# A change to a kernel

A Trainium2 kernel in raw Bass. Each change is traced through the code before it is run; then its result is given, and at the end why.

## The inputs

From the reference program:

~~~python
D_MODEL = 1024
BATCH = 1
SEQ = 512
DEPTH = 1
HEAD_DIM = 64
N_HEADS_A = 4
N_HEADS_C = 4
N_HEADS_D = 4
CONV_CH = 4 * HEAD_DIM
CONV_K = 3
MIX_WIDTH = (N_HEADS_A + N_HEADS_C + N_HEADS_D) * HEAD_DIM + CONV_CH
N_GROUPS = MIX_WIDTH // HEAD_DIM
BLOCK = 128
CMP_LEN = 32
CMP_STRIDE = 16
CMP_HIDDEN = 256
SEL_BLOCK = 64
N_SELECT = 16
NSA_WINDOW = 512
N_NSA_BRANCH = 3
DILATED_CONFIGS = ((128, 1), (512, 4), (2048, 16))
D_FF = -(-(8 * D_MODEL) // (3 * 256)) * 256
A_COLS = N_HEADS_A * HEAD_DIM + 6 * HEAD_DIM + N_NSA_BRANCH * N_HEADS_A
IN_COLS = A_COLS + 3 * CONV_CH + 3 * N_HEADS_C * HEAD_DIM + 3 * N_HEADS_D * HEAD_DIM
NEG_INF = -1e30
FORCE_SCORE = 1e6
RMS_EPS = 1e-6
DEPTH_2 = 4
N_MIXERS = 4
N_A = (DEPTH_2 + 3) // 4
N_B = (DEPTH_2 + 2) // 4
N_C = (DEPTH_2 + 1) // 4
N_D = DEPTH_2 // 4
A_HEADS = 4
A_DV = D_MODEL // A_HEADS
A_DK = A_DV // 2
A_CHUNK = 64
A_IN = 2 * A_HEADS * A_DK + 2 * A_HEADS * A_DV + 2 * A_HEADS
B_HEAD_DIM = 64
B_WINDOW = 128
def setup_inputs(seed=0):
    out = dict(first_inputs(seed))
    for name, value in second_inputs(seed + 1).items():
        if name != "x":
            out[name + "_2"] = value
    return out
def setup_inputs(seed=0):
    import zlib
    import numpy as np
    out = dict(_drawn_inputs(seed))
    spreads = {}
    factors = {'g_q_nsa': 8.0,
     'g_k_cmp': 8.0,
     'g_k_slc': 8.0,
     'g_k_win': 8.0,
     'pe_k_cmp': 6.171,
     'g_q_dil': 8.0,
     'g_k_dil': 6.82,
     'g_out': 3.294,
     'g_ffn': 4.542,
     'ada_b_2': 5.364,
     'mlstm_norm_2': 64.0,
     'swa_sinks_2': 8.0,
     'hgrn_lower_bounds_2': 5.836,
     'hgrn_norm_2': 8.0,
     'diff_norm_2': 31.824}
    for name, (base, spread) in spreads.items():
        noise = np.random.default_rng([zlib.crc32(name.encode()), seed]).standard_normal(out[name].shape)
        drawn = base * np.exp(spread * noise) if base else spread * noise
        out[name] = jnp.asarray(drawn.astype(out[name].dtype))
    for name, factor in factors.items():
        out[name] = (out[name] * factor).astype(out[name].dtype)
    return out
~~~

## The kernel

This version passes the check below. Parts that the changes do not touch are left out, as marked.

~~~python
from collections import namedtuple
from contextlib import ExitStack, contextmanager
import numpy as np
import concourse.bass as bass
import concourse.mybir as mybir
F32 = mybir.dt.float32
F32R = mybir.dt.float32r
I32 = mybir.dt.int32
ACT = mybir.ActivationFunctionType
ALU = mybir.AluOpType
AX_X = mybir.AxisListType.X
P = 128
S = 512
D = 1024
DT = D // P
# ... lines 16 to 18 left out
TT = S // P
SLOT = 8 * P
RING = 4
# ... lines 22 to 32 left out
LAM_INIT = [0.8 - 0.6 * float(np.exp(-0.3 * i)) for i in range(LAYERS)]
# ... lines 34 to 37 left out
W_IN_COLS = np.cumsum([0, 256, 64, 64, 64, 64, 64, 64, 12, 256, 256, 256, 256, 256, 256, 256, 256, 256])
# ... lines 39 to 55 left out
def _columns():
    at = 0
    for name, width in [("g_mix", 8), ("g_ffn", 8), ("g_out", 8), ("g_q_nsa", 1), ("g_k_slc", 1), ("g_k_win", 1),
                        ("g_k_cmp", 1), ("g_q_dil", 1), ("g_k_dil", 1), ("conv_w", 6), ("pe", 32), ("gate_w", 96),
                        ("b_gate", 12), ("w2", 256), ("c", 8), ("ada_b", 192), ("ln_g", 64), ("ln_b", 64),
                        ("mlstm_gw", 64), ("mlstm_b", 2), ("mlstm_norm", 8), ("sinks", 16), ("lower", 32),
                        ("hgrn_norm", 8), ("diff_norm", 1), ("diff_lambda", 256)]:
        COLS[name] = (at, width)
# ... lines 64 to 70 stand in the diff
    p, f = np.arange(P)[:, None], np.arange(P)[None, :]
# ... lines 72 to 78 stand in the diff
    logmult = np.where((dist >= 0) & (mult > 0), np.log(np.maximum(mult, 1)) / SCALE, NEG)
    big = np.concatenate([dist, causal, logmult], 1).astype(np.float32)
    layer = np.zeros((5, P, LAYER_CONST), np.float32)
    t = np.arange(TT)[:, None] * P
    dc = (p[:, :, None] + t[None]) - (np.arange(NCMP) * CMP_STRIDE + CMP_LEN - 1)[None, None, :]
# ... lines 84 to 86 left out
    layer[0, :, 248:372] = np.where(dc >= 0, 0.0, NEG)
    layer[0, :, 384:512] = p >= f
    layer[0, :, 512:640] = p < f
    layer[0, :, 640:768] = np.where(p < f, 0.0, NEG)
# ... lines 91 to 94 left out
    layer[1, :, 512:640] = np.where(p <= f, 0.0, -NEG)
    rope = np.zeros((P, P), np.float32)
# ... lines 97 to 100 left out
    inv = np.zeros((P, 1), np.float32)
    for b in (0, HD):
        for j in range(16):
            inv[b + j, 0] = np.float32(ROPE_THETA) ** np.float32(-(j % 8) * 2.0 / 16)
    band = (P + p) - np.arange(2 * P)[None, :]
    for at in (2, 4):
        layer[at, :, 0:128] = rope
        layer[at, :, 128:129] = inv
    layer[2, :, 256:512] = np.where((band >= 0) & (band < 128), 0.0, NEG)
# ... lines 110 to 134 left out
def wait(eng, semaphore, value):
    if not isinstance(value, int) or value > 0:
        eng.wait_ge(semaphore, value)
# ... lines 138 to 140 left out
        tiles, values = IN_PROJ[part]
        n += len(tiles) + len(values) + (8 if part == "first" else 0) + DT + 2 * FT + 3 * DT
    return n
def program(nc, xT, wstream, ada, cols, kept, bigc, layerc, pos, yT, parts):
    slots_total = stream_length(parts)
    ctx = ExitStack()
    with ctx:
        base = 16512
        top = [0]
        def place(name, shape, dt, at=None):
            size = int(np.prod(shape[1:]))
# ... lines 152 to 167 left out
        kp = place("kept", [P, sum(KEPT.values())], F32)
# ... lines 169 to 177 left out
        sq = [place(f"sq{r}", [P, S], F32, big + 20480 + r * S) for r in range(2)]
        rt = [place(f"rt{r}", [P, S], F32, big + 21504 + r * S) for r in range(2)]
# ... lines 180 to 186 left out
        for name, at in (("first", s1), ("late", big + 13312)):
# ... lines 188 to 191 left out
        bias = place("bias", [P, 4, S], F32, s1 + 3104)
# ... lines 193 to 202 left out
        ml_v = place("ml_v", [P, TT, D], F32, big + 16 * S)
# ... lines 204 to 214 left out
        hg_v = place("hg_v", [P, TT, D], F32, big + 24 * S)
# ... lines 216 to 221 left out
        df_v = place("df_v", [P, TT, D], F32, big + 16 * S)
        bank = [ctx.enter_context(nc.psum_tensor(f"bank{b}", [P, S], F32)) for b in range(8)]
        def kept_at(name):
            at = 0
            for k, w in KEPT.items():
                if k == name:
# ... lines 228 to 234 stand in the diff
        dist, causal, logmult = tables[:, 0, :], tables[:, 1, :], tables[:, 2, :]
        gates = small[:, 0:48]
        kcmp = small[:, 48:80]
        vcmp = small[0:32, 80:144]
        att_min = [small[:, 144 + r:145 + r] for r in range(2)]
# ... lines 240 to 245 left out
        hid_cmp = place("hid_cmp", [P, 4, 32], F32, s1 + 5648)
        hid_pre = place("hid_pre", [P, 4, 32], F32, s1 + 5776)
        ml_w = small[:, 0:16]
        lb = small[:, 0:8]
        one_lb = small[:, 8:16]
# ... lines 251 to 257 stand in the diff
                 "st_scores", "st_scaled", "st_log", "st_keep", "st_suffix", "st_arg", "st_attn", "st_pv", "st_out",
                 "rope_ready", "rope_mm", "rope_out", "rope_ang", "ml_gate", "ml_pre", "ml_log", "ml_rows",
                 "ml_turn", "ml_w", "ml_floor", "ml_floor_kept", "ml_spread", "ml_diag", "ml_exp", "ml_a", "ml_den", "ml_num", "ml_out", "ml_sig",
                 "hg_lb", "hg_lbe", "hg_sig", "hg_dec", "hg_log", "hg_diff", "hg_e", "hg_qk", "hg_mm", "hg_put",
                 "hg_pv", "hg_out", "hg_gate", "hg_zero", "lam_in", "lam_exp", "lam_done", "stored",
                 "act_chain", "dve_chain"]
        sm = namedtuple("Semaphores", names)(*[ctx.enter_context(nc.semaphore(name)) for name in names])
# ... lines 265 to 268 left out
        def job(q, k, width, bias_ap, values, **more):
            return dict(q=q, k=k, w=width, bias=bias_ap, v=values, sink=None, vis=None, gate=None, first=True,
                        last=True, dv=HD, row=0, dest=None) | more
        def nsa_jobs():
            jobs = []
            for hd in range(NSA_HEADS):
                b = HD * (hd % 2)
                for i in range(TT):
# ... lines 277 to 279 left out
                    tok = dict(bias_ap=bias[:, hd, S - w:S])
# ... lines 281 to 289 left out
        def dil_jobs():
            jobs = []
            for hd in range(4):
                for i in range(TT):
                    q, w = half(6 + hd // 2, hd)[:, i * P:(i + 1) * P], (i + 1) * P
                    jobs.append(job(q, half(17 + hd // 2, hd)[:, 0:w], w, bias[:, hd, S - w:S],
# ... lines 296 to 322 left out
        def item(src, mat, scale, gain, out, mul=None):
            return dict(src=src, mat=mat, scale=scale, gain=gain, out=out, mul=mul)
        halves32 = block64[:, 48:80]
# ... lines 326 to 337 left out
        def out_norms(part):
            if part == "first":
                return [item([proj[:, t, :]], halves32, 1.0, [col("g_out", t)], [[proj[:, t, :]]]) for t in range(DT)]
            if part == 0:
                return [item([proj[:, 2 * g + e, :] for e in range(2)], ones[:, 0:32], 1 / 256,
# ... lines 343 to 345 left out
            if part == 2:
                return [item([proj[:, t, :]], ones[:, 0:32], 1 / P, [col("hgrn_norm", t)], [[proj[:, t, :]]],
                             [proj[:, 16 + t, :]]) for t in range(DT)]
            if part == 3:
                return [item([proj[:, t, :]], ones[:, 0:32], 1 / P, [lam_w[:, 5:6]], [[proj[:, t, :]]]) for t in range(DT)]
# ... lines 351 to 361 left out
        def _(sp):
# ... lines 363 to 423 left out
            else:
                sp.wait_ge(sm.ln_x, 2 * DT * (len(parts) - 1))
# ... lines 426 to 428 left out
        def _(pool):
# ... lines 430 to 441 left out
            def hgrn():
# ... lines 443 to 447 left out
                for hd in range(8):
                    for at in range(9):
                        m, i, b = hd * 10 + at, hd * 9 + at, LV[at]
                        pool.wait_ge(sm.hg_e, i + 1)
                        wait(pool, sm.hg_mm, m - 2)
# ... lines 453 to 461 left out
                def link(ins):
                    nonlocal steps
                    steps += 1
                    ins.then_inc(sm.conv_step, 1)
                    pool.wait_ge(sm.conv_step, steps)
# ... lines 467 to 492 left out
        def _(pe):
            n = Counts()
            mm, turn = nc.tensor.matmul, nc.tensor.transpose
            def slot_products(k, i, step, pairs, first, last):
                pe.wait_ge(sm.lo_done, k + 1 + step * i)
                r = k % RING
                for at, (out, w, hi, lo) in enumerate(pairs):
                    begin, end = first and w == 0, last and w == len(pairs) - 1
                    mm(out, w_hi[r][:, at, :], hi, start=first and at == 0, stop=False)
                    mm(out, w_hi[r][:, at, :], lo, start=False, stop=False)
                    op = mm(out, w_lo[r][:, at, :], hi, start=False, stop=last and at == len(pairs) - 1)
# ... lines 504 to 530 left out
            def value_slot(k, mt, s, i=0, step=0):
                pe.wait_ge(sm.lo_done, k + 1 + step * i)
                hi, lo = (w[k % RING][:, :, :].rearrange("p (c t) m -> p c (t m)", c=2) for w in (w_hi, w_lo))
                for t in range(TT):
# ... lines 535 to 537 left out
                    for c in range(2):
                        d = 2 * s + c
                        mm(out, h_hi[:, d, tok], hi[:, c, :], start=d == 0, stop=False)
                        mm(out, h_hi[:, d, tok], lo[:, c, :], start=False, stop=False)
                        op = mm(out, h_lo[:, d, tok], hi[:, c, :], start=False, stop=d == DT - 1)
                op.then_inc(sm.slot_used, 1)
            def value_tile(k, mt, between):
# ... lines 545 to 547 left out
                for t in range(TT):
                    out, tok = bank[mt % 4][:, t * P:(t + 1) * P], slice(t * P, (t + 1) * P)
                    for c in range(DT):
                        mm(out, h_hi[:, c, tok], w_hi[r][:, c, :], start=c == 0, stop=False)
                        mm(out, h_hi[:, c, tok], w_lo[r][:, c, :], start=False, stop=False)
                        op = mm(out, h_lo[:, c, tok], w_hi[r][:, c, :], start=False, stop=c == DT - 1)
# ... lines 554 to 569 left out
            def early_chunk(c):
                k, mt = n["slot"], n["mt"]
                pe.wait_ge(sm.part_lo, n["part"] + c + 1)
                for q in range(EARLY):
                    if c == 0:
                        wait(pe, sm.lin_free, mt + q - 3)
                        pe.wait_ge(sm.lo_done, k + q + 1)
                    r, out = (k + q) % RING, bank[(mt + q) % 4][:, :]
                    mm(out, w_hi[r][:, c, :], h_hi[:, c, :], start=c == 0, stop=False)
                    mm(out, w_hi[r][:, c, :], h_lo[:, c, :], start=False, stop=False)
                    op = mm(out, w_lo[r][:, c, :], h_hi[:, c, :], start=False, stop=c == DT - 1)
# ... lines 581 to 602 left out
            def sum_x(part_sum):
                def add(c, mt):
                    if c == DT - 2:
                        n.add(ln=1)
                        pe.wait_ge(sm.ln_part, n["ln"])
                        mm(bank[5][:, :], ones, part_sum[:, :], start=True, stop=False)
                    if c == DT - 1:
                        pe.wait_ge(sm.lin_free, mt + DT)
                        mm(bank[5][:, :], ones, x[:, c, :], start=False, stop=True).then_inc(sm.ln_mean, 1)
                return add
# ... lines 613 to 626 stand in the diff
            def group_sum(items, t):
                it = items[t]
                for u in range(len(it["src"])):
                    n.add(gt=1)
                    pe.wait_ge(sm.g_sq, n["gt"])
                    rows, at = it["src"][u].shape[0], 32 * (t % 4)
                    mm(bank[6 + t // 4][at:at + 32, :], it["mat"], sq[(n["gt"] - 1) % 2][0:rows, :], start=u == 0,
                       stop=u == len(it["src"]) - 1).then_inc(sm.g_sum, 1)
            def group_spread(part, t, outs):
                at, q = 32 * (t % 4), t // 4
                pe.wait_ge(sm.g_inv, n["gq"] + q + 1)
                wait(pe, sm.g_out, n["gn"] + t - len(outs) + 1)
                mm(bank[outs[t % len(outs)]][:, :], spread_rows(part)[at:at + 32, :], rt[q][at:at + 32, :], start=True,
                   stop=True).then_inc(sm.g_spread, 1)
# ... lines 641 to 653 left out
            def attention(jobs, bufs):
                a, g = n["att"], n["att_g"]
                for step in range(len(jobs) + 3):
                    if step < len(jobs):
                        j, it = step, jobs[step]
                        wait(pe, sm.att_ready, a + j - 1)
                        mm(bank[j % 2][:, 0:it["w"]], it["q"], it["k"], start=True,
                           stop=True).then_inc(sm.att_scores, 1)
                    if 2 <= step <= len(jobs) + 1:
                        j, it = step - 2, jobs[step - 2]
                        pe.wait_ge(sm.att_normed, a + j + 1)
                        wait(pe, sm.att_copied, a + j - 1)
                        at = 0
                        for t, (_, keys) in enumerate(it["v"]):
                            op = turn(bank[2 + j % 2][0:keys, t * P:(t + 1) * P], bufs["p"][j % 2][:, at:at + keys],
                                      ident)
                            at += keys
                        op.then_inc(sm.att_turned, 1)
                    if step >= 3:
                        j, it = step - 3, jobs[step - 3]
                        pe.wait_ge(sm.att_copied, a + j + 1)
                        if it["first"]:
                            g += 1
                            wait(pe, sm.att_out, g - 4)
                        out = bank[4 + g % 4][it["row"]:it["row"] + it["dv"], 0:P]
                        for t, (v, keys) in enumerate(it["v"]):
                            op = mm(out, v, bufs["pt"][j % 2][0:keys, t * P:(t + 1) * P],
# ... lines 681 to 683 left out
            def first_values():
# ... lines 685 to 687 left out
                for s, kind in enumerate(VALUES_AND_BLOCKS):
# ... lines 689 to 699 left out
                    if s == 0:
                        for b, tile in ((0, 9), (1, 10)):
                            for t in range(TT):
                                op = turn(bank[7][:, (b * TT + t) * HD:(b * TT + t + 1) * HD],
                                          proj[HD:P, tile, t * P:(t + 1) * P], ident[HD:P, HD:P])
# ... lines 705 to 719 left out
                for m in range(2):
                    op = mm(bank[4][0:HD, 0:32], w2[0][:, m, :], hid_cmp[:, m, :], start=m == 0, stop=m == 1)
                for m in range(2):
                    op = mm(bank[5][0:32, 128:128 + HD], hid_cmp[:, 2 + m, :], w2[1][:, m, :], start=m == 0, stop=m == 1)
                op.then_inc(sm.cmp_mm, 1)
                pe.wait_ge(sm.cmp_sq, 1)
                mm(bank[4][0:HD, 64:96], block64[0:HD, 0:HD], hid_pre[0:HD, 0, :], start=True,
# ... lines 727 to 733 left out
            def stick_breaking():
                suffix, every = lc[:, 384:512], ones
                pe.wait_ge(sm.att_out, n["att_g"])
                for h0 in (0, 2):
                    for e in range(2):
                        hd = h0 + e
                        q, k = half(4 + hd // 2, hd), half(15 + hd // 2, hd)
                        wait(pe, sm.st_out, hd - 1)
                        for j in range(TT):
                            op = mm(bank[4 * e + j][:, 0:CW[j]], k[:, j * P:(j + 1) * P], q[:, j * P:S], start=True,
                                    stop=True)
                        op.then_inc(sm.st_scores, 1)
                    for e in range(2):
                        pe.wait_ge(sm.st_keep, h0 + e + 1)
                        for j in range(TT):
                            for jj in range(j, TT):
                                op = mm(bank[4 * e + j][:, P * (jj - j):CW[j]], suffix if jj == j else every,
                                        st_l[e][:, CO[jj]:CO[jj] + CW[jj]], start=jj == j, stop=jj == TT - 1)
                        op.then_inc(sm.st_suffix, 1)
                    for e in range(2):
                        hd, b = h0 + e, HD * e
                        pe.wait_ge(sm.st_attn, hd + 1)
                        for j in range(TT):
                            op = mm(bank[4 * e][b:b + HD, j * P:S], first_v[:, j, hd * HD:(hd + 1) * HD],
                                    st_z[e][:, CO[j]:CO[j] + CW[j]], start=j == 0, stop=j == TT - 1)
                        op.then_inc(sm.st_pv, 1)
            def turned_halves(t):
                wait(pe, sm.rope_out, n["rope"] - 1)
                mm(bank[4 + n["rope"] % 2][:, :], lc[:, 0:128], proj[:, t, :], start=True,
                   stop=True).then_inc(sm.rope_mm, 1)
                n.add(rope=1)
            def mlstm_gates():
                gw = col("mlstm_gw", 0, 64).rearrange("p (c g) -> p c g", c=DT)
                for g in range(2):
                    for c in range(DT):
                        op = mm(bank[6 + g][0:4, :], gw[:, c, 4 * g:4 * g + 4], h_tmp[:, c, :], start=c == 0,
                                stop=c == DT - 1)
                op.then_inc(sm.ml_gate, 1)
            def mlstm():
                pe.wait_ge(sm.ml_rows, 1)
                for t in range(TT):
                    op = turn(bank[0][:, 4 * t:4 * t + 4], ml_r[0:4, 4, t * P:(t + 1) * P], ident[0:4, 0:4])
                op.then_inc(sm.ml_turn, 1)
                pe.wait_ge(sm.ml_w, 1)
                for hd in range(4):
                    op = mm(bank[(1, 6, 7, 2)[hd]][:, :], lc[0:4, hd * P:(hd + 1) * P], ml_r[0:4, 6, :], start=True, stop=True)
                op.then_inc(sm.ml_floor, 1)
                pe.wait_ge(sm.ml_floor_kept, 1)
                def scores(hd):
                    q, k = proj[:, 2 * hd, :], proj[:, 2 * hd + 1, :]
                    wait(pe, sm.ml_a, hd)
                    mm(bank[0][:, :], lc[0:4, hd * P:(hd + 1) * P], ml_r[0:4, 5, :], start=True, stop=True)
                    for j in range(TT):
                        op = mm(bank[2 + j][:, 0:CW[j]], k[:, j * P:(j + 1) * P], q[:, j * P:S], start=True, stop=True)
                    op.then_inc(sm.ml_spread, 1)
                scores(0)
                for hd in range(4):
# ... lines 791 to 794 left out
                    wait(pe, sm.ml_out, hd)
                    for j in range(TT):
                        op = mm(bank[6][:, j * P:S], ones, a[:, CO[j]:CO[j] + CW[j]], start=j == 0, stop=j == TT - 1)
                    op.then_inc(sm.ml_den, 1)
                    for e in range(2):
                        for j in range(TT):
                            op = mm(bank[7 if e else 1][:, j * P:S], ml_v[:, j, hd * 256 + e * P:hd * 256 + (e + 1) * P],
                                    a[:, CO[j]:CO[j] + CW[j]], start=j == 0, stop=j == TT - 1)
                    op.then_inc(sm.ml_num, 1)
            def hgrn():
                def values(hd):
                    pe.wait_ge(sm.hg_put, hd * 10 + 10)
                    wait(pe, sm.hg_out, hd - 1)
                    for j in range(TT):
                        op = mm(bank[6 + hd % 2][:, j * P:S], hg_v[:, j, hd * P:(hd + 1) * P],
                                hg_p[hd % 2][:, j, 0:CW[j]], start=j == 0, stop=j == TT - 1)
                    op.then_inc(sm.hg_pv, 1)
                for hd in range(8):
                    for at, b in enumerate(LV + [0]):
                        m = hd * 10 + at
                        pe.wait_ge(sm.hg_qk, m + 1)
                        wait(pe, sm.hg_put, m - 2)
                        kk = hg_t[m % 3][:, :] if b else hg_k[:, hd, :]
                        qq = hg_q[m % 3][:, :] if b else proj[:, hd, :]
                        if b == 256:
                            for j in range(2):
                                op = mm(bank[j][:, 0:256], kk[:, j * P:(j + 1) * P], qq[:, 256:S], start=True, stop=True)
                        elif b == 128:
                            for j in (0, 2):
                                op = mm(bank[2][:, j * 64:j * 64 + P], kk[:, j * P:(j + 1) * P],
                                        qq[:, (j + 1) * P:(j + 2) * P], start=True, stop=True)
                        else:
                            for j in range(TT):
                                op = mm(bank[3 + m % 3][:, j * P:(j + 1) * P], kk[:, j * P:(j + 1) * P],
# ... lines 829 to 833 left out
            def ffn(with_ada, sums):
                early_tiles()
                k, mt, a = n["slot"], n["mt"], n["ada"]
                def ada_sums(g, i):
# ... lines 838 to 840 left out
                    for j in range(8):
                        op = mm(bank[7][:, j:j + 1], ada_acc[:, j * P:(j + 1) * P], ones[:, 0:1], start=True, stop=True)
# ... lines 843 to 855 left out
            for at, part in enumerate(parts):
                tiles, values = IN_PROJ[part]
                n.add(lc=2 if part == "first" else 1)
                if part == "first":
                    mean_squares()
                early_tiles()
                if part == "first":
                    gw = col("gate_w", 0, 96).rearrange("p (c g) -> p c g", c=DT)
                    for t in range(TT):
                        for c in range(DT):
                            op = mm(bank[6][:, t * 12:(t + 1) * 12], h_tmp[:, c, t * P:(t + 1) * P], gw[:, c, :],
# ... lines 867 to 907 left out
                if part != "first":
                    mean_squares()
                ffn(at + 1 < len(parts), None if part == "first" else sum_x(sum_down))
                if part != "first":
                    mean_squares()
        @block.scalar
        def _(act):
            n = Counts()
            fn = nc.scalar.activation
            def link(ins):
                n.add(act_chain=1)
                ins.then_inc(sm.act_chain, 1)
                act.wait_ge(sm.act_chain, n["act_chain"])
            def split(t, i=0, step=0):
                if not isinstance(i, int) or t < slots_total:
# ... lines 923 to 925 left out
                    fn(w_hi[t % RING][:, :, :], raw[t % RING][:, :, :], ACT.Copy).then_inc(sm.hi_done, 1)
            def split_ahead(count):
# ... lines 928 to 934 left out
                full = (count - done) // RING
                if k + LEAD + count > slots_total:
                    full = 0
                if full:
                    with loop(act, full) as i:
                        for q in range(RING):
                            split(k + done + q + LEAD, i, RING)
                for q in range(done + full * RING, count):
                    split(k + q + LEAD)
            def mean_squares(eps, ready):
                for c in range(DT):
                    ready(c)
                    wait(act, sm.n_sum, n["sq"] + c - 1)
# ... lines 948 to 954 stand in the diff
                for c in range(DT + 1):
                    if normed and c < DT:
                        add_bias(c)
                    if c:
                        act.wait_ge(sm.h_ready, n["h"] + c)
                        high(c - 1, h_tmp[:, c - 1, :])
                        if scaled:
# ... lines 962 to 968 stand in the diff
                fn(x[:, c, :], x[:, c, :], ACT.Identity,
                   bias=col("ln_b", n["ln_at"] * 8 + c)).then_inc(sm.ln_x, 1)
            def group_squares(items, t):
                for src in items[t]["src"]:
                    wait(act, sm.g_sum, n["gt"] - 1)
                    fn(sq[n["gt"] % 2][0:src.shape[0], :], src, ACT.Square).then_inc(sm.g_sq, 1)
                    n.add(gt=1)
            def group_root(items, q):
                it, per = items[4 * q], len(items[0]["src"])
                n.add(gr=4 * per)
                act.wait_ge(sm.g_sum, n["gr"])
                fn(rt[q][:, :], bank[6 + q][:, :], ACT.Sqrt, bias=eps6, scale=it["scale"]).then_inc(sm.g_root, 1)
# ... lines 981 to 992 left out
            def attention(jobs, bufs):
                a = n["att"]
                for step in range(len(jobs) + 1):
                    if step < len(jobs):
# ... lines 997 to 999 left out
                        wait(act, sm.att_turned, a + j - 1)
                        fn(bufs["p"][j % 2][:, 0:w], bufs["s"][j % 2][:, 0:w], ACT.Exp, bias=att_min[j % 2],
                           scale=-1.0, accum_out=att_sum[j % 2]).then_inc(sm.att_exp, 1)
                    if step >= 1:
                        j, it = step - 1, jobs[step - 1]
                        act.wait_ge(sm.att_turned, a + j + 1)
                        wait(act, sm.att_pv, a + j - 1)
                        r, w = it["v"][0][1], len(it["v"]) * P
                        fn(bufs["pt"][j % 2][0:r, 0:w], bank[2 + j % 2][0:r, 0:w], ACT.Copy).then_inc(sm.att_copied, 1)
                n.add(att=len(jobs))
            def first_projections():
# ... lines 1011 to 1013 left out
                for kv in range(2):
                    fn(blk_hi[:, kv, :, :], blk[:, kv, :, :], ACT.Copy).then_inc(sm.blk_hi_done, 1)
# ... lines 1016 to 1024 left out
                fn(hid_cmp[:, :, :].rearrange("p a n -> p (a n)"), bank[5][:, 0:128],
                   ACT.Gelu_apprx_tanh).then_inc(sm.cmp_act, 1)
                act.wait_ge(sm.cmp_mm, 1)
                fn(hid_pre[0:HD, 0, :], bank[4][0:HD, 0:32], ACT.Square).then_inc(sm.cmp_sq, 1)
                act.wait_ge(sm.cmp_mm, 2)
                fn(hid_pre[0:HD, 1, :], bank[4][0:HD, 64:96], ACT.Sqrt, bias=eps6[0:HD, :]).then_inc(sm.cmp_root, 1)
            def first_mixer():
# ... lines 1032 to 1034 left out
                for h0 in (0, 2):
                    for e in range(2):
                        z, s = st_z[e], st_e[e]
                        act.wait_ge(sm.st_scores, h0 + e + 1)
                        wait(act, sm.st_pv, h0 + e - 1)
                        for j in range(TT):
                            op = fn(z[:, CO[j]:CO[j] + CW[j]], bank[4 * e + j][:, 0:CW[j]], ACT.Copy, scale=SCALE)
                        link(op)
                        link(fn(s[:, :], z[:, :], ACT.Abs))
                        link(fn(s[:, :], s[:, :], ACT.Exp, scale=-1.0))
                        fn(s[:, :], s[:, :], ACT.Ln, bias=1.0).then_inc(sm.st_log, 1)
                    for e in range(2):
                        act.wait_ge(sm.st_arg, h0 + e + 1)
                        fn(st_z[e][:, :], st_e[e][:, :], ACT.Exp).then_inc(sm.st_attn, 1)
                attention(dil_jobs(), AT["first"])
            def rope_tables():
                n.add(rt=1)
                for f in range(2):
                    act.wait_ge(sm.rope_ang, 2 * n["rt"] - 1 + f)
                    fn(rope_cs[:, 1 - f, :], rope_t[f][:, :], ACT.Sin).then_inc(sm.rope_ready, 1)
            def mlstm_gates():
# ... lines 1056 to 1058 left out
                link(fn(ml_r[0:4, 2, :], ml_r[0:4, 1, :], ACT.Abs))
                link(fn(ml_r[0:4, 2, :], ml_r[0:4, 2, :], ACT.Exp, scale=-1.0))
                fn(ml_r[0:4, 2, :], ml_r[0:4, 2, :], ACT.Ln, bias=1.0).then_inc(sm.ml_log, 1)
                split_ahead(8)
                act.wait_ge(sm.ml_pre, 2)
                fn(ml_r[0:4, 6, :], ml_r[0:4, 2, :], ACT.Exp, scale=-1.0).then_inc(sm.ml_rows, 1)
                for t in range(8, 16):
                    act.wait_ge(sm.lin_free, mt + t + 1)
                    op = fn(proj[:, t, :], proj[:, t, :], ACT.Sigmoid)
                op.then_inc(sm.ml_sig, 1)
                split_ahead(8)
            def mlstm():
                act.wait_ge(sm.ml_floor, 1)
                for hd in range(4):
                    op = fn(ml_x[:, hd, :], bank[(1, 6, 7, 2)[hd]][:, :], ACT.Copy)
                op.then_inc(sm.ml_floor_kept, 1)
                act.wait_ge(sm.ml_w, 1)
                for hd in range(4):
                    act.wait_ge(sm.ml_diag, hd + 1)
                    for j in range(TT - 1):
                        fn(ml_e[:, CO[j] + P:CO[j] + CW[j]], bank[0][:, (j + 1) * P:S], ACT.Exp, scale=-1.0,
                           bias=ml_w[:, 4 * j + hd:4 * j + hd + 1])
                    for j in range(TT):
                        op = fn(ml_e[:, CO[j]:CO[j] + P], ml_d[:, j * P:(j + 1) * P], ACT.Exp, scale=-1.0,
                                bias=ml_w[:, 4 * j + hd:4 * j + hd + 1])
                    op.then_inc(sm.ml_exp, 1)
                act.wait_ge(sm.ml_out, 4)
            def hgrn_gates():
# ... lines 1087 to 1089 left out
                fn(lb_w[:, 0:32], lb_w[:, 0:32], ACT.Exp).then_inc(sm.hg_lbe, 1)
                split_ahead(8)
                for h0 in (0, 4):
                    for hd in range(h0, h0 + 4):
                        act.wait_ge(sm.lin_free, mt + 9 + hd)
                        fn(hg_k[:, hd, :], proj[:, 8 + hd, :], ACT.Sigmoid, scale=-1.0)
                        fn(proj[:, 8 + hd, :], proj[:, 8 + hd, :], ACT.Sigmoid).then_inc(sm.hg_sig, 1)
                    split_ahead(4 if h0 == 0 else 8)
                for hd in range(8):
                    act.wait_ge(sm.hg_dec, hd + 1)
                    fn(proj[:, 8 + hd, :], proj[:, 8 + hd, :], ACT.Ln).then_inc(sm.hg_log, 1)
                split_ahead(4)
                for t in range(16, 24):
                    act.wait_ge(sm.lin_free, mt + t + 1)
                    op = fn(proj[:, t, :], proj[:, t, :], ACT.Silu)
                op.then_inc(sm.hg_gate, 1)
            def hgrn():
                for e in range(72):
                    act.wait_ge(sm.hg_diff, e + 1)
                    fn(hg_d[e % 3][:, :], hg_d[e % 3][:, :], ACT.Exp).then_inc(sm.hg_e, 1)
                act.wait_ge(sm.hg_out, 8)
            def ffn():
                k, mt, m0, p0 = n["slot"], n["mt"], n["m"], n["part"]
                def up(q, i):
                    wait(act, sm.part_lo, p0 + q - 1 + 4 * i)
                    act.wait_ge(sm.slot_used, k + 2 * q + 1 + 8 * i)
                    fn(sil[q % 2], bank[(mt + 2 * q) % 4][:, :], ACT.Silu).then_inc(sm.sil_done, 1)
# ... lines 1117 to 1120 left out
                    fn(hid_hi[:, q + 4 * i, :], sil[q % 2], ACT.Copy).then_inc(sm.part_hi, 1)
# ... lines 1122 to 1131 left out
            normed = False
            def first_slots(c):
                if 2 <= c < 2 + LEAD:
                    split(c - 2)
            for at, part in enumerate(parts):
# ... lines 1137 to 1143 stand in the diff
                    act.wait_ge(sm.gate_pre, 1)
                    fn(gates, gates, ACT.Sigmoid).then_inc(sm.gate_out, 1)
                if part == "first":
                    first_projections()
                elif part == 0:
# ... lines 1149 to 1171 left out
                else:
                    act.wait_ge(sm.lam_in, 1)
                    fn(lam_w[:, 2:4], lam_w[:, 0:2], ACT.Exp).then_inc(sm.lam_exp, 1)
                    attention(diff_jobs(), AT["late"])
                n.add(out=n_groups(part))
                wait(act, sm.att_out, n["out"])
# ... lines 1178 to 1180 left out
                    for c in range(DT):
                        high(c, proj[:, c, :])
                    n.add(part=DT)
                if part == "first":
                    k, mt = n["slot"], n["mt"]
# ... lines 1186 to 1192 stand in the diff
                    n.add(mt=DT)
                    centred_squares()
                    n["ln_at"] = 2 * part
                split_input(part != "first", part != "first")
                ffn()
# ... lines 1198 to 1204 left out
        def _(dve):
            n = Counts()
            v = nc.vector
            def link(ins):
                n.add(dve_chain=1)
                ins.then_inc(sm.dve_chain, 1)
                dve.wait_ge(sm.dve_chain, n["dve_chain"])
            def low(c, src):
                n.add(part=1)
                dve.wait_ge(sm.part_hi, n["part"])
                v.tensor_tensor(h_lo[:, c, :], src, h_hi[:, c, :].bitcast(F32), ALU.subtract).then_inc(sm.part_lo, 1)
            inverse_root = bank[4][:, :]
# ... lines 1217 to 1225 stand in the diff
                for c in range(DT + 1):
                    if c < DT:
                        v.scalar_tensor_tensor(h_tmp[:, c, :], x[:, c, :], col(gain, c), inverse_root, ALU.mult,
                                               ALU.mult).then_inc(sm.h_ready, 1)
                    if c:
                        low(c - 1, h_tmp[:, c - 1, :])
            def normed_tile(c, gain_at):
                v.scalar_tensor_tensor(x[:, c, :], x[:, c, :], col("ln_g", gain_at * 8 + c), inverse_root, ALU.mult,
                                       ALU.mult).then_inc(sm.ln_y, 1)
            def modulated_input(layer, sub, gain_at):
                normed = gain_at is not None
                for c in range(DT + 2):
                    if normed and c < DT:
                        normed_tile(c, gain_at)
                    if 1 <= c <= DT:
                        if normed:
                            dve.wait_ge(sm.ln_x, n["lx"] * DT + c)
                        v.tensor_scalar(h_tmp[:, c - 1, :], x[:, c - 1, :], mod_col(layer, sub, ONE_SCALE, c - 1),
                                        mod_col(layer, sub, SHIFT, c - 1), ALU.mult, ALU.add).then_inc(sm.h_ready, 1)
# ... lines 1245 to 1247 left out
            def centre():
                n.add(ln=1)
                dve.wait_ge(sm.ln_mean, n["ln"])
                for c in range(DT):
                    v.scalar_tensor_tensor(x[:, c, :], bank[5][:, :], -1.0 / D, x[:, c, :], ALU.mult,
                                           ALU.add).then_inc(sm.ln_centred, 1)
                root()
# ... lines 1255 to 1273 left out
            def add_residual(slots, layer=None, sub=None, part_sum=None):
                if layer is not None:
                    n.add(xs=DT)
                    dve.wait_ge(sm.x_scaled, n["xs"])
                for m in range(DT):
# ... lines 1279 to 1281 left out
                    else:
# ... lines 1283 to 1285 left out
                        if 1 <= m < DT - 1:
# ... lines 1287 to 1289 left out
                            else:
                                op.then_inc(sm.ln_part, 1)
                dve.wait_ge(sm.lin_free, n["mt"])
            def group_inverse(q):
                n.add(gq=1)
                dve.wait_ge(sm.g_root, n["gq"])
                v.reciprocal(rt[q][:, :], rt[q][:, :]).then_inc(sm.g_inv, 1)
            def group_norm(items, t, banks):
# ... lines 1298 to 1300 left out
                dve.wait_ge(sm.g_spread, n["gn"] + t + 1)
# ... lines 1302 to 1321 left out
            def attention(jobs, bufs):
                a, g = n["att"], n["att_g"]
                for step in range(len(jobs) + 4):
                    if step < len(jobs):
# ... lines 1326 to 1328 left out
                        wait(dve, sm.att_exp, a + j - 1)
                        if sink is not None:
                            v.tensor_copy(s[:, w:w + 1], sink)
                        v.tensor_tensor_reduce(s[:, 0:w], bank[j % 2][:, 0:w], it["bias"], -SCALE,
                                               BIG if sink is None else sink, ALU.add, ALU.min,
                                               att_min[j % 2]).then_inc(sm.att_ready, 1)
                    if 1 <= step <= len(jobs):
# ... lines 1336 to 1338 left out
                        link(v.reciprocal(inv, att_sum[j % 2]))
# ... lines 1340 to 1354 left out
            def first_between(t):
                if t == 12:
                    link(v.memset(blk[:, :, :, :], 0.0))
                    pe_cols = col("pe", 0, 32).rearrange("p (a c) -> p a c", a=2)
                    for kv in range(2):
                        rows = slice(HD * kv, HD * kv + HD)
                        tok = proj[rows, 8, :].rearrange("p (n r) -> p r n", r=CMP_STRIDE)
                        for par in range(2):
                            for c1 in range(2):
                                op = v.tensor_tensor(
                                    blk[HD * par:HD * par + HD, kv, 8 * c1:8 * c1 + 8, 0:NCMP],
                                    tok[:, par::2, c1:c1 + NCMP],
                                    pe_cols[rows, par, 8 * c1:8 * c1 + 8].unsqueeze(2).to_broadcast([HD, 8, NCMP]), ALU.add)
                    op.then_inc(sm.blk_ready, 2)
                elif t == 15:
                    dve.wait_ge(sm.layer_const_loaded, 32)
                    for hd in range(NSA_HEADS):
                        v.scalar_tensor_tensor(bias[:, hd, :], dist, -SLOPES_A[hd] / SCALE, causal, ALU.mult, ALU.add)
# ... lines 1373 to 1379 left out
            def first_values():
# ... lines 1381 to 1399 left out
                link(v.reciprocal(hid_pre[0:HD, 1, :], hid_pre[0:HD, 1, :]))
# ... lines 1401 to 1407 left out
            def first_mixer():
                attention(nsa_jobs(), AT["first"])
                stick_breaking()
                for hd in range(4):
                    op = v.scalar_tensor_tensor(bias[:, hd, :], dist, -SLOPES_D[hd] / SCALE, logmult, ALU.mult, ALU.add)
# ... lines 1413 to 1440 left out
            def rope_tables():
                n.add(rt=1, lcw=0)
                ang, y = rope_t[2], rope_t[3]
                dve.wait_ge(sm.pos_loaded, 16 * n["rt"])
# ... lines 1445 to 1458 left out
            def rope(tiles):
                dve.wait_ge(sm.rope_ready, 2 * n["rt"])
# ... lines 1461 to 1487 left out
            def mlstm():
                dve.wait_ge(sm.ml_turn, 1)
                v.tensor_copy(ml_w, bank[0][:, 0:16]).then_inc(sm.ml_w, 1)
                def diagonal(hd):
                    dve.wait_ge(sm.ml_spread, hd + 1)
                    v.tensor_tensor(ml_d[:, :].rearrange("p (t q) -> p t q", t=TT),
                                    bank[0][:, :].rearrange("p (t q) -> p t q", t=TT),
                                    lc[:, 512:640].unsqueeze(1).to_broadcast([P, TT, P]), ALU.add).then_inc(sm.ml_diag, 1)
# ... lines 1496 to 1522 left out
            def hgrn_gates(t):
                low = col("lower", 0, 32).rearrange("p (l c) -> p c l", l=4)
                top, e = lb_w[:, 32:40], lb_w[:, 0:32]
                if t == 3:
                    link(v.tensor_reduce(top, low, AX_X, ALU.max))
                    v.tensor_tensor(e.rearrange("p (l c) -> p l c", l=4),
                                    col("lower", 0, 32).rearrange("p (l c) -> p l c", l=4),
                                    top.unsqueeze(1).to_broadcast([P, 4, 8]), ALU.subtract).then_inc(sm.hg_lb, 1)
# ... lines 1531 to 1539 left out
                elif t in (19, 23):
                    for hd in range(t - 19, t - 15):
# ... lines 1542 to 1545 left out
                        v.tensor_scalar(f, f, tiny, None, ALU.max).then_inc(sm.hg_dec, 1)
# ... lines 1547 to 1551 left out
            def hgrn():
# ... lines 1553 to 1555 left out
                def decays(hd, at):
# ... lines 1557 to 1560 left out
                    wait(dve, sm.hg_qk, hd * 10 + (-3, -2, 0, 1, 2, 3, 4, 5, 6)[at])
                    v.tensor_tensor(d[0], mid, early, ALU.subtract)
                    v.tensor_tensor(d[1], late, mid, ALU.subtract).then_inc(sm.hg_diff, 1)
                def put(hd, at):
                    m, b, weights = hd * 10 + at, (LV + [0])[at], hg_p[hd % 2]
                    dve.wait_ge(sm.hg_mm, m + 1)
                    wait(dve, sm.hg_put, m)
                    if b == 256:
                        wait(dve, sm.hg_pv, hd - 1)
# ... lines 1570 to 1661 left out
            for at, part in enumerate(parts):
# ... lines 1663 to 1694 left out
                else:
                    lambdas()
                    dve.wait_ge(sm.rope_out, n["rope"])
                    v.tensor_copy(lam_w[:, 4:5], eps6).then_inc(sm.mix_ready, 1)
                    attention(diff_jobs(), AT["late"])
                wait(dve, sm.att_out, n["att_g"])
# ... lines 1701 to 1739 left out
        tiles, values = IN_PROJ[part]
# ... lines 1741 to 1788 left out
    return np.ascontiguousarray(np.concatenate([pack[name] for name in COLS], 1))
# ... lines 1790 to 1808 left out
~~~

## The check

Each version is built for the chip and then run in the instruction-level simulator with its race detector on. The run must end, and the outputs must be finite and agree with the reference within bounds. A version can fail by a data race, a semaphore race, a deadlock, NaN or inf, wrong values, a read of memory that it has not written, or a refusal by the build. The simulator fills memory that was never written with NaN and refuses most reads of bytes that still belong to an earlier tile.

## Change 1, to the kernel above

~~~diff
--- before.py
+++ after.py
@@ -64,7 +64,7 @@
         at += width
     return at
 NCOLS = _columns()
-KEPT = {"ident": 128, "ones": 128, "block64": 128, "eps6": 1, "eps5": 1, "tiny": 1}
+KEPT = {"ident": 128, "ones": 128, "block64": 128, "eps6": 1, "tiny": 1, "eps6_32": 1, "eps5_32": 1}
 LAYER_CONST = 1024
 BIG_CONST = 3 * S
 def constants():
@@ -72,7 +72,7 @@
     u = np.arange(S)[None, :]
     ident = (p == f).astype(np.float32)
     kept = np.concatenate([ident, np.ones((P, P)), (p // HD == f // HD) / HD, np.full((P, 1), 1e-6),
-                           np.full((P, 1), 1e-5), np.full((P, 1), 1e-19)], 1).astype(np.float32)
+                           np.full((P, 1), 1e-19), np.full((P, 1), 32 * 32 * 1e-6), np.full((P, 1), 32 * 32 * 1e-5)], 1).astype(np.float32)
     dist = p + (S - P) - u
     causal = np.where(dist >= 0, 0.0, NEG)
     mult = (dist <= 128).astype(int) + (dist % 4 == 0) + (dist % 16 == 0)
@@ -228,7 +228,8 @@
                     return kp[:, at:at + w]
                 at += w
         ident, ones, block64 = kept_at("ident"), kept_at("ones"), kept_at("block64")
-        eps6, eps5, tiny = kept_at("eps6"), kept_at("eps5"), kept_at("tiny")
+        eps6, tiny = kept_at("eps6"), kept_at("tiny")
+        eps6_32, eps5_32 = kept_at("eps6_32"), kept_at("eps5_32")
         def col(name, j=0, n=1):
             a = COLS[name][0]
             return co[:, a + j:a + j + n]
@@ -251,7 +252,7 @@
         lb_w = small[:, 16:80]
         names = ["const_loaded", "layer_const_loaded", "pos_loaded", "hi_done", "lo_done", "slot_used", "lin_free",
                  "ada_used", "ada_sum", "ada_mod", "cond_done", "sil_done", "part_hi", "part_lo", "n_sq", "n_sum",
-                 "n_root", "n_diag", "n_spread", "h_ready", "ln_part", "ln_mean", "ln_centred", "ln_y", "ln_x", "x_scaled", "g_sq", "g_sum", "g_root", "g_inv", "g_spread",
+                 "n_root", "n_inv", "n_spread", "h_ready", "ln_part", "ln_mean", "ln_centred", "ln_y", "ln_x", "x_scaled", "g_sq", "g_sum", "g_root", "g_inv", "g_spread",
                  "g_out", "att_scores", "att_ready", "att_exp", "att_normed", "att_turned", "att_copied", "att_pv",
                  "att_out", "gate_in", "gate_pre", "gate_out", "blk_ready", "blk_hi_done", "blk_lo_done",
                  "cmp_act", "cmp_mm", "cmp_sq", "cmp_root", "cmp_out", "v_turned", "v_out", "conv_step", "mix_ready",
@@ -613,14 +614,17 @@
             def sum_squares(c, mt):
                 pe.wait_ge(sm.n_sq, n["sq"] + 1)
                 for t in range(TT):
-                    op = mm(bank[6][:, t:t + 1], sq[c % 2][:, t * P:(t + 1) * P], ones[:, 0:1], start=c == 0 and t == 0,
-                            stop=c == DT - 1 and t == TT - 1)
+                    op = mm(bank[6][32 * t:32 * t + 32, 0:P], ones[:, 0:32], sq[c % 2][:, t * P:(t + 1) * P],
+                            start=c == 0, stop=c == DT - 1)
                 op.then_inc(sm.n_sum, 1)
                 n.add(sq=1)
                 if c == DT - 1:
                     n.add(norm=1)
-                    pe.wait_ge(sm.n_diag, n["norm"])
-                    mm(bank[4][:, :], ones, rt[1][:, :], start=True, stop=True).then_inc(sm.n_spread, 1)
+                    pe.wait_ge(sm.n_inv, n["norm"])
+                    for t in range(TT):
+                        op = mm(bank[4][:, t * P:(t + 1) * P], ones[32 * t:32 * t + 32, :], rt[0][32 * t:32 * t + 32, 0:P],
+                                start=True, stop=True)
+                    op.then_inc(sm.n_spread, 1)
             def mean_squares():
                 for c in range(DT):
                     sum_squares(c, 0)
@@ -948,7 +952,7 @@
                     fn(sq[c % 2][:, :], x[:, c, :], ACT.Square).then_inc(sm.n_sq, 1)
                 n.add(sq=DT)
                 act.wait_ge(sm.n_sum, n["sq"])
-                fn(rt[0][:, 0:TT], bank[6][:, 0:TT], ACT.Sqrt, bias=eps, scale=1 / D).then_inc(sm.n_root, 1)
+                fn(rt[0][:, 0:P], bank[6][:, 0:P], ACT.Sqrt, bias=eps, scale=32 * 32 / D).then_inc(sm.n_root, 1)
             def high(c, src):
                 fn(h_hi[:, c, :], src, ACT.Copy).then_inc(sm.part_hi, 1)
             def split_input(normed, scaled):
@@ -962,7 +966,7 @@
                             nc.scalar.mul(x[:, c - 1, :], x[:, c - 1, :], ALPHA).then_inc(sm.x_scaled, 1)
                 n.add(h=DT, part=DT)
             def centred_squares():
-                mean_squares(eps5, lambda c: act.wait_ge(sm.ln_centred, n["ln"] * DT + c + 1))
+                mean_squares(eps5_32, lambda c: act.wait_ge(sm.ln_centred, n["ln"] * DT + c + 1))
                 n.add(ln=1)
             def add_bias(c):
                 act.wait_ge(sm.ln_y, (n["ln"] - 1) * DT + c + 1)
@@ -1137,7 +1141,7 @@
                 tiles, values = IN_PROJ[part]
                 n.add(lc=2 if part == "first" else 1)
                 if part == "first":
-                    mean_squares(eps6, first_slots)
+                    mean_squares(eps6_32, first_slots)
                 split_input(normed, part != "first")
                 if part == "first":
                     fn(cond[:, :], col("c", 0, 8), ACT.Silu).then_inc(sm.cond_done, 1)
@@ -1186,7 +1190,7 @@
                     def whole(c):
                         split(k + c + LEAD)
                         act.wait_ge(sm.lin_free, mt + c + 1)
-                    mean_squares(eps6, whole)
+                    mean_squares(eps6_32, whole)
                     n.add(slot=DT, mt=DT)
                 else:
                     split_ahead(DT)
@@ -1217,9 +1221,7 @@
             def root():
                 n.add(root=1)
                 dve.wait_ge(sm.n_root, n["root"])
-                link(v.reciprocal(rt[0][:, 0:TT], rt[0][:, 0:TT]))
-                v.tensor_tensor(rt[1][:, :].rearrange("p (t q) -> p t q", t=TT), ident.unsqueeze(1).to_broadcast([P, TT, P]),
-                                rt[0][:, 0:TT].unsqueeze(2).to_broadcast([P, TT, P]), ALU.mult).then_inc(sm.n_diag, 1)
+                v.reciprocal(rt[0][:, 0:P], rt[0][:, 0:P]).then_inc(sm.n_inv, 1)
                 dve.wait_ge(sm.n_spread, n["root"])
             def rms_input(gain):
                 root()
~~~

### Trace

1. The hunks, in order.
 - `KEPT` drops `eps5` and gains `eps6_32` and `eps5_32`.
 - `constants()` appends 1e-19, 1024e-6 and 1024e-5 in the kept table.
 - The names `eps6`, `tiny`, `eps6_32`, `eps5_32` are bound from `kp`.
 - Semaphore `n_diag` becomes `n_inv`.
 - `sum_squares` writes `bank[6][32t:32t+32, 0:P]` instead of `bank[6][:, t:t+1]`. The spread into `bank[4]` becomes four matmuls reading `rt[0]` in 32-row slices.
 - The ACT Sqrt now covers `rt[0][:, 0:P]` with scale 1024/D.
 - Three callers pass the new eps columns.
 - `root()` on DVE loses the link and the diagonal product into `rt[1]`, and keeps one reciprocal on `rt[0][:, 0:P]`.

2. Constant table. The dictionary order is ident, ones, block64, eps6, tiny, eps6_32, eps5_32. The concatenation is ident, ones, block64, 1e-6, 1e-19, 1024e-6, 1024e-5. The widths sum to 384 + 4 = 388, against 387 before, so `kp` grows by 4 bytes per partition. Each name finds its own value. The printed callers use no `eps5` any more; lines left out cannot be checked.

3. Arithmetic. Stationary `ones[:, 0:32]` is K=128, M=32; moving `sq[c % 2][:, t*P:(t+1)*P]` is K=128, N=128. Each of the 32 output rows in quadrant t holds the sum over 128 partitions, and over c = 0..7 the full sum ss of each token. Sqrt gives sqrt(1024·ss/1024 + 1024·eps) = 32·sqrt(ss/D + eps). The reciprocal is 1/(32·rms). The spread sums K=32 equal rows, giving 1/rms on all 128 partitions, for tokens tP to tP+127. The values and eps scaling are right for both 1e-6 and 1e-5.

4. Accumulation bits in `bank[6]`. Is `start=c == 0` for every t a fault, where formerly only t=0 had it? At c=0, t=0 clears quadrant 0, t=1 quadrant 1, t=2 quadrant 2 and t=3 quadrant 3. The Trainium skill's PSUM page states that the zero region is the bank times the quadrants written, and groups in different quadrants are independent. At c=3 all four add; at c=7 all four stop. Each quadrant has precisely one start, so no partial sum is lost. These four use all 128 rows, so they are column tiles of one row range; different column tiles may access one bank. `group_sum` already writes 32-row outputs at 32·(t % 4), so the start partitions, 96 included, are legal.

5. Does Sqrt read unwritten PSUM? It reads `bank[6][:, 0:P]`; the four quadrants cover 128 partitions by 128 columns. It waits `n_sum` at `n["sq"]`, raised by the t=3 matmul of c=7, the last in PE order. TensorE matmuls complete in program order, so the earlier three are complete too. All bytes are written.

6. `sq` reuse. ACT waits `n_sum` at `n["sq"] + c - 1` before square c. For c=2 that is one completed c=0 group, whose increment sits on the t=3 matmul. Slot 0 is free by then; for c=7, c=5's group has freed slot 1. This hazard is closed.

7. `rt[0]` ordering. ACT writes it and raises `n_root`; DVE waits `n_root`, inverts in place and raises `n_inv`; PE waits `n_inv` at `n["norm"]`. One increment per norm meets one count per norm: 1, 2, and so on. The removed link ordered the reciprocal against the removed product only; no DVE reader of `rt[0]` remains there. The next ACT write of `rt[0]` follows an `n_sum` or `g_sum` raised by a later PE matmul, after the spread reads. This closes the new PE-read against ACT-write pair. Columns 4 to 127 of `rt[0]` are newly touched here, but `group_root` already writes the whole tile; overlays at that address stand partly in lines left out.

8. `bank[4]` against its readers. DVE reads `inverse_root` after `n_spread`. That increment is on the t=3 matmul, which completes last, so all four column blocks are there. The next spread needs `n_inv`, which DVE raises after its previous reads and their intervening waits. No cross-engine overlap shows.

9. The spread matmuls among themselves. The lines are `mm(bank[4][:, t * P:(t + 1) * P], ones[32 * t:32 * t + 32, :], rt[0][32 * t:32 * t + 32, 0:P], start=True, stop=True)`, in a bare loop over t.
 - t=0: rows 0-31, output columns 0-127.
 - t=1: rows 32-63, columns 128-255.
 - t=2: rows 64-95, columns 256-383.
 - t=3: rows 96-127, columns 384-511.

 Each has K=32 and starts at its own partition, so each lands in its own row tile, and all outputs span four quadrants of one bank. Starts clear bits only, and each block is a single matmul, so the bits do no harm. Is the bank shared in time? The Trainium skill's TensorE page says row tiles at distinct row groups run concurrently, starting about 4 ns apart.

10. Does anything separate them? There is one `pe.wait_ge(sm.n_inv, ...)` before the loop and one `then_inc` after it, nothing between. Queue order alone does not prevent overlap: the PSUM page says different row tiles may not access one bank at the same time and leaves synchronisation to software. It measured two such writes into one bank and quadrant as `PSUM_COLLISION` from 4 fp32 columns up; here there are 128. Disjoint columns do not help, since the rule goes by bank and quadrant.

11. Comparison with the other sliced products. `group_spread` also takes 32-row slices, but sends consecutive t to `bank[outs[t % len(outs)]]` and waits `g_out` before reusing one. `stick_breaking` puts the two 64-row halves in banks `4 * e + j`, apart. The old spread was a single K=128 product. So the printed code holds no earlier case of unordered row tiles in one bank.

12. Weighing. Constants, values, bits, semaphore counts and SBUF hazards all close. What remains is the four row-tile writes into `bank[4]`, met at the very first norm of part "first" and on every schedule, since no wait lies between them. If the check treats TensorE writes as ordered by their queue alone, the version would pass with correct numbers; that leaves real doubt. The forecast is a PSUM bank conflict in the first spread.

Verdict before the run: it fails with a data race (chance of passing: 42 in 100).

### Result

The version failed with a data race.

~~~text
PsumBankConflict: PSUM bank conflict (core 0): PE WRITE(bank4) and the earlier PE WRITE(bank4) both use PSUM bank 4, partitions 0-31, and nothing orders them: the earlier instruction is PE instruction #33 and engine PE is only synchronized with PE instructions through #32. PSUM collision: two Tensor Engine matmuls from different row tiles (stationary operands at SBUF partitions 0 and 32, tiling mode 32x128) write the same PSUM bank quadrant (partitions 0-127 and 0-127) without ordering. The PE array runs different row tiles of one tiling mode concurrently; on trn2 this is NRT error 1004 (PSUM_COLLISION) at 4 or more fp32 columns per matmul and silently wrong sums at 1-2 columns.
Prior Instruction I-2182 :  PE Matmult wait:S[n_inv]>=1 out=[dt.float32@bank4_set:[[512, 128], [1, 128]]] in=[dt.float32@rt0_81_set:[[512, 32], [1, 128]], dt.float32@kept_69_set+128:[[388, 32], [1, 128]]] start_tensor_calc=True stop_tensor_calc=True tile_size=(32, 128) tile_position=(0, 0) 
Current Instruction I-2183 :  PE Matmult out=[dt.float32@bank4_set+128:[[512, 128], [1, 128]]] in=[dt.float32@rt0_81_set+16384:[[512, 32], [1, 128]], dt.float32@kept_69_set+12544:[[388, 32], [1, 128]]] start_tensor_calc=True stop_tensor_calc=True tile_size=(32, 128) tile_position=(32, 0) 
~~~

## Trying a fix

Steps 9 and 10 found this fault: I-2182 is the t=0 spread at stationary partition 0 and I-2183 the t=1 spread at partition 32, both writing `bank4`. A repair that keeps these four row tiles in `bank4` must order all three successive pairs; self-waits on a separate semaphore leave `n_spread` counts unchanged.

~~~diff
--- before.py
+++ after.py
@@ -262,5 +262,5 @@
                  "hg_lb", "hg_lbe", "hg_sig", "hg_dec", "hg_log", "hg_diff", "hg_e", "hg_qk", "hg_mm", "hg_put",
                  "hg_pv", "hg_out", "hg_gate", "hg_zero", "lam_in", "lam_exp", "lam_done", "stored",
-                 "act_chain", "dve_chain"]
+                 "act_chain", "dve_chain", "spread_step"]
         sm = namedtuple("Semaphores", names)(*[ctx.enter_context(nc.semaphore(name)) for name in names])
         raw_loaded = [ctx.enter_context(nc.semaphore(f"raw_loaded{r}")) for r in range(RING)]
@@ -623,4 +623,7 @@
                     pe.wait_ge(sm.n_inv, n["norm"])
                     for t in range(TT):
+                        if t:
+                            op.then_inc(sm.spread_step, 1)
+                            pe.wait_ge(sm.spread_step, (TT - 1) * (n["norm"] - 1) + t)
                         op = mm(bank[4][:, t * P:(t + 1) * P], ones[32 * t:32 * t + 32, :], rt[0][32 * t:32 * t + 32, 0:P],
                                 start=True, stop=True)
~~~

Each of the first three spreads raises `spread_step`, and the next waits for its completion, so no two row tiles write `bank[4]` together. The counts run 1 to 3, then 4 to 6, and only PE touches them. The last spread alone raises `n_spread`, as DVE expects. The remaining risk is a hidden overlay on `rt[0]`, the semaphore total, or a later bank conflict; the printed orderings make these unlikely. Chance of passing: 86 in 100.

The patched version passed the check.

The pass confirms that ordering the three successive pairs of row tiles closes the conflict. It cures the fault and keeps the whole change. What it gives up is the overlap of the four spreads, and it adds one semaphore with three waits per norm. The printed code shows no second place to mend. The overlay on `rt[0]` that the forecast feared did not show. The patched version was not run on a chip.

## Why change 1 failed

The deciding rule stands in the message and in the Trainium skill's page on PSUM: different row tiles may not access one bank at the same time, and software must order them. Before the change these lines were protected because the spread was one product, `mm(bank[4][:, :], ones, rt[1][:, :], start=True, stop=True)`, whose stationary operand filled all 128 rows, so no second row tile existed. A chip would be harmed too: that page measured error 1004 at 4 or more fp32 columns, and each matmul here has 128.

The trace in hindsight. The forecast was right, and steps 9 and 10 decided it. The doubt in step 12, whether the check takes queue order alone as enough between TensorE writes, is settled: across row tiles of one tiling mode that write the same PSUM bank quadrant it does not. Step 4, that the `bank[6]` column tiles are safe, agrees with the patched version, which keeps that loop unchanged. Steps 2 and 7 left unseen lines open: other uses of `eps5`, and overlays at `rt[0]`. The patched version shows neither as a failure, and no second fault was named.

To carry over. When TensorE products of one tiling mode have stationary operands in different row tiles, as when one full-height product is split by partition, check that those writing the same quadrant of one PSUM bank are ordered by a completion wait or an explicit drain, even when their columns are disjoint.
